# A change to a kernel

A Trainium2 kernel in raw Bass. Each change is traced through the code before it is run; then its result is given, and at the end why.

## The inputs

From the reference program:

~~~python
D_MODEL = 1024
BATCH = 1
SEQ = 256
DEPTH = 2
CHUNK = 64
Q_BLOCK = 128
SPARSE_Q_BLOCK = 64
D_MIX = D_MODEL
D_A = D_MIX // 2
D_B = D_MIX - D_A
HEAD_DIM = 64
A_HEADS = D_A // HEAD_DIM
B_HEADS = D_B // (2 * HEAD_DIM)
B_VDIM = 2 * HEAD_DIM
IDX_HEADS = 4
IDX_DIM = 64
TOPK_MAX = 256
ROPE_THETA = 500000.0
ROT_DIM = HEAD_DIM // 4
EPS = 1e-6
D_PLE = 256
NEG_INF = -1e30
D_IN = 3 * D_A + IDX_HEADS * IDX_DIM + IDX_DIM + IDX_HEADS + D_A + 4 * D_B
kernel_name = "hybrid_dsa_diffattn_sandwich_ple"
_drawn_inputs = setup_inputs
def setup_inputs(seed: int = 0) -> dict:
    key = jax.random.key(seed)
    ks = jax.random.split(key, 14)
    f32 = jnp.float32
    def nrm(k, shape, scale):
        return jax.random.normal(k, shape, f32) * scale
    return {
        "x": nrm(ks[0], (BATCH, SEQ, D_MODEL), 1.0),
        "p": nrm(ks[1], (DEPTH, BATCH, SEQ, D_PLE), 1.0),
        "pre_norm_g": 1.0 + nrm(ks[2], (DEPTH, D_MODEL), 0.02),
        "w_in": nrm(ks[3], (DEPTH, D_MODEL, D_IN), D_MODEL ** -0.5),
        "w_out": nrm(ks[4], (DEPTH, D_MIX, D_MODEL), D_MIX ** -0.5),
        "post_norm_g": 1.0 + nrm(ks[5], (DEPTH, D_MODEL), 0.02),
        "lambda_q1": nrm(ks[6], (DEPTH, HEAD_DIM), 0.1),
        "lambda_k1": nrm(ks[7], (DEPTH, HEAD_DIM), 0.1),
        "lambda_q2": nrm(ks[8], (DEPTH, HEAD_DIM), 0.1),
        "lambda_k2": nrm(ks[9], (DEPTH, HEAD_DIM), 0.1),
        "subln_g": 1.0 + nrm(ks[10], (DEPTH, B_VDIM), 0.02),
        "w_ple_gate": nrm(ks[11], (DEPTH, D_MODEL, D_MODEL), D_MODEL ** -0.5),
        "w_ple_proj": nrm(ks[12], (DEPTH, D_PLE, D_MODEL), D_PLE ** -0.5),
        "ple_norm_g": 1.0 + nrm(ks[13], (DEPTH, D_MODEL), 0.02),
    }
def setup_inputs(seed=0):
    import zlib
    import numpy as np
    out = dict(_drawn_inputs(seed))
    spreads = {}
    factors = {}
    for name, (base, spread) in spreads.items():
        noise = np.random.default_rng([zlib.crc32(name.encode()), seed]).standard_normal(out[name].shape)
        drawn = base * np.exp(spread * noise) if base else spread * noise
        out[name] = __import__('jax').numpy.asarray(drawn.astype(out[name].dtype))
    for name, factor in factors.items():
        out[name] = (out[name] * factor).astype(out[name].dtype)
    return out
~~~

## The kernel

This version passes the check below. Parts that the changes do not touch are left out, as marked.

~~~python
import math
from contextlib import ExitStack
import concourse.bass as bass
from concourse import mybir
DEPTH, SEQ, D_MODEL, D_PLE = 2, 256, 1024, 256
P = 128
NB = SEQ // P
KT = D_MODEL // P
HEAD = 64
CHUNK = 64
TOPK = min(256, SEQ // 4)
D_HALF = D_MODEL // 2
A_HEADS, B_HEADS, IDX_HEADS = 8, 4, 4
ROT = HEAD // 4
EPS = 1e-6
NEG = -1e30
INADMISSIBLE = -1e38
TAKEN = -3e38
IDX_W = IDX_HEADS * HEAD + HEAD + IDX_HEADS
N = 512
_sizes = [D_HALF, D_HALF, D_HALF, IDX_HEADS * HEAD, HEAD, IDX_HEADS, D_HALF, D_HALF, D_HALF, D_HALF, D_HALF]
_off = [sum(_sizes[:i]) for i in range(len(_sizes))]
COL = dict(QA=_off[0], KA=_off[1], VA=_off[2], IDX=_off[3], GA=_off[6], QB=_off[7], KB=_off[8], VB=_off[9],
           GB=_off[10])
KU = 2
IN_CHUNKS = ["IDX", "QB", "KB", "VB", "QA", "KA", "VA", "GA", "GB"]
UNITS = [("PLE", n, 0, KU, N) for n in range(2)]
# ... lines 28 to 31 left out
U = len(UNITS)
FIRST = {}
for _i, _u in enumerate(UNITS):
    FIRST.setdefault(_u[0], _i)
LAST_OF = {(_u[0], _u[1]): _i for _i, _u in enumerate(UNITS)}
UQ = KT // KU
B0_ORDER = [("PLE", 0), ("PLE", 1)] + [(c, 0) for c in IN_CHUNKS] + [("WO", 0), ("WO", 1), ("WG", 0), ("WG", 1)]
RAW_SLOTS, SLOTS = 5, 9
UE = KU * N
def layer_steps(L):
    out = []
    def mms(chunk, order, side):
        for i, (u, b) in enumerate(order):
            out.append(("mm", FIRST[chunk] + u, b))
            out.extend(side.get(i, ()))
    both = [(u, b) for u in range(UQ) for b in range(NB)]
    one = lambda b, n=UQ: [(u, b) for u in range(n)]
    ple = [(n, b) for n in range(2) for b in range(NB)]
    t8 = lambda src, b: [("t8", src, b, 0), ("t8", src, b, 1)]
    if L == 0:
        out += [("pT", 0), ("pre", 0, 0)]
        mms("PLE", ple, {1: t8("h", 0), 3: [("pre", 1, 0)]})
        mms("IDX", one(0), {})
    else:
        mms("PLE", ple, {0: [("ple0", 1, 1, L - 1)] + t8("h", 0), 2: [("ple1", 1, L - 1)]})
        mms("IDX", one(0), {0: [("pre", 1, L)]})
    mms("QB", one(0), {1: t8("h", 1)})
    mms("IDX", one(1), {})
    mms("QB", one(1), {1: [("TI", 0)], 2: [("D", 0)], 3: [("D", 1)]})
    mms("KB", both, {0: [("TI", 1), ("topk", 0, 0)], 1: [("T", "QB", 0), ("topk", 0, 1)], 2: [("D", 2), ("topk", 0, 2)],
                     3: [("D", 3)], 4: [("T", "QB", 1), ("topk", 0, 3)], 5: [("topk", 0, 4), ("lam",)],
                     6: [("topk", 0, 5)], 7: [("topk", 0, 6)]})
    mms("VB", both, {0: [("topk", 0, 7)], 1: [("topk", 1, 0)], 2: [("T", "KB", 0)], 3: [("S", 0)],
                     4: [("T", "KB", 1), ("R", 0)], 5: [("S", 1)], 6: [("R", 1)], 7: [("S", 2), ("PT", 0)]})
    mms("QA", both, {0: [("R", 2), ("topk", 1, 1)], 1: [("S", 3), ("PV", 0)], 2: [("hv", 0), ("R", 3)],
                     3: [("S", 4), ("hn", 0)], 4: [("R", 4), ("PT", 1)], 5: [("S", 5)], 6: [("R", 5), ("PV", 1)],
                     7: [("PT", 2), ("topk", 1, 2)]})
    mms("KA", both, {0: [("topk", 1, 3)], 1: [("PV", 2)], 2: [("T", "QA", 0), ("hv", 1), ("topk", 1, 4)], 3: [("hn", 1)],
                     4: [("T", "QA", 1)], 5: [("topk", 1, 5)], 6: [("topk", 1, 6)], 7: [("topk", 1, 7)]})
    mms("VA", both, {2: [("T", "KA", 0)], 3: [("S", 6)], 4: [("T", "KA", 1), ("R", 6)], 5: [("S", 7), ("PT", 3)],
                     6: [("S", 8), ("R", 7)], 7: [("S", 9), ("R", 8), ("PT", 4)]})
    mms("GA", both, {0: [("S", 10), ("R", 9), ("PT", 5)], 1: [("PV", 3), ("PT", 6), ("R", 10)], 2: [("S", 11), ("PV", 4)],
                     3: [("PV", 5), ("PT", 7), ("R", 11)], 4: [("PV", 6), ("PT", 8)], 5: [("PV", 7)], 6: [("PV", 8)]})
    mms("GB", one(0), {})
    mms("GB", one(1), {2: t8("y", 0)})
    mms("WO", one(0, 2 * UQ), {4: t8("y", 1) + [("post0", 0, 0)]})
    mms("WO", one(1, 2 * UQ), {0: [("post0", 0, 1)], 1: [("post1", 0)], 4: t8("x", 0) + [("post0", 1, 0)],
                               5: [("pT", L + 1)] if L + 1 < DEPTH else []})
    mms("WG", one(0, 2 * UQ), {0: [("post0", 1, 1)], 1: [("post1", 1)], 4: t8("x", 1) + [("ple0", 0, 0, L)]})
    mms("WG", one(1, 2 * UQ), {0: [("ple0", 0, 1, L)], 1: [("ple1", 0, L)],
                               3: [("pre", 0, L + 1)] if L + 1 < DEPTH else [], 4: [("ple0", 1, 0, L)]})
    if L + 1 == DEPTH:
        out += [("ple0", 1, 1, L), ("ple1", 1, L)]
    return out
def all_steps():
    steps = [(L, s) for L in range(DEPTH) for s in layer_steps(L)]
    last_use = {}
    for pos, (L, s) in enumerate(steps):
        if s[0] == "mm":
            last_use[L * U + s[1]] = pos
    splits = [[] for _ in steps]
    at = 2
    for g in range(DEPTH * U):
        at = max(at, 2 + g // 2 if g < SLOTS else last_use[g - SLOTS] + 2)
        splits[at].append(g)
    return steps, splits
def build(nc, x, p, pre_norm_g, w_in, w_out, post_norm_g, lambda_q1, lambda_k1, lambda_q2, lambda_k2, subln_g,
          w_ple_gate, w_ple_proj, ple_norm_g, rope, out):
    fp32, f32r, bf16 = mybir.dt.float32, mybir.dt.float32r, mybir.dt.bfloat16
    ALU, ACT, AX = mybir.AluOpType, mybir.ActivationFunctionType, mybir.AxisListType
    STEPS, SPLITS = all_steps()
    ctx = ExitStack()
    with ctx:
        def sb(name, shape, dt=fp32):
            return ctx.enter_context(nc.sbuf_tensor(name, shape, dt))
        def sem(name):
            return ctx.enter_context(nc.semaphore(name))
# ... lines 109 to 111 left out
        resid = sb("resid", [P, NB, D_MODEL])
        work = sb("work", [P, NB, D_MODEL])
# ... lines 114 to 121 left out
        gate = sb("gate", [P, NB, D_HALF])
        qT = [sb("qT_b", [P, 4, SEQ]), sb("qT_a", [P, 4, SEQ])]
        kT = [sb("kT_b", [P, 4, SEQ]), sb("kT_a", [P, 4, SEQ])]
        y_mix = [qT[g][:, :, :].rearrange("p j t -> p (j t)").rearrange("p (b n) -> p b n", b=NB) for g in range(2)]
        probs = sb("probs", [P, 4, N])
        pT = sb("pT", [P, 3, 4, P])
# ... lines 128 to 133 left out
        junk = sb("junk", [P, D_MODEL], bf16)
        g_pre = sb("g_pre", [P, D_MODEL])
        g_post = sb("g_post", [P, D_MODEL])
        g_ple = sb("g_ple", [P, D_MODEL])
        g_sub = sb("g_sub", [P, P])
        g_subs = sb("g_subs", [P, P])
        lam_in = sb("lam_in", [P, 4, HEAD])
        lam_prod = sb("lam_prod", [P, 2, HEAD])
        lam_s = sb("lam_s", [P, 2])
        lam_e = sb("lam_e", [P, 2])
        neg_lam = sb("neg_lam", [P, 1])
        rot_tab = sb("rot_tab", [P, NB, 2 * ROT])
# ... lines 146 to 152 left out
        row_rec = sb("row_rec", [P, 2, NB, 8])
# ... lines 154 to 156 left out
        rstd = sb("rstd", [P, 3, NB])
# ... lines 158 to 160 left out
        scale_h = sb("scale_h", [P, NB, B_HEADS])
        minus_half = sb("minus_half", [P, B_HEADS])
        proj = [ctx.enter_context(nc.psum_tensor(f"proj{i}", [P, N], fp32)) for i in range(4)]
        sc = [ctx.enter_context(nc.psum_tensor(f"sc{i}", [P, N], fp32)) for i in range(2)]
        tr = ctx.enter_context(nc.psum_tensor("tr", [P, N], fp32))
        pv = ctx.enter_context(nc.psum_tensor("pv", [P, N], fp32))
# ... lines 167 to 172 left out
        gpre_in = [sem(f"gpre_in{L}") for L in range(DEPTH)]
        rope_in, gpost_in, gple_in, small_in = (sem(n) for n in ("rope_in", "gpost_in", "gple_in", "small_in"))
        const_done = sem("const_done")
        sq_done = [sem(f"sq_done{i}") for i in range(3)]
# ... lines 177 to 180 left out
        ptr_done, p_hi_done, p_lo_done = sem("ptr_done"), sem("p_hi_done"), sem("p_lo_done")
# ... lines 182 to 187 left out
        s_done, max_done, exp_done, mix_done = (sem(n) for n in ("s_done", "max_done", "exp_done", "mix_done"))
        pv_done, pv_out = sem("pv_done"), sem("pv_out")
        sqh_done, varh_done, rstdh_done = sem("sqh_done"), sem("varh_done"), sem("rstdh_done")
        sig_done, glu_done, y_done = sem("sig_done"), sem("glu_done"), sem("y_done")
        wo_scaled, wg_sig, e_done = sem("wo_scaled"), sem("wg_sig"), sem("e_done")
        lam_sum, lam_exp, lam_done = sem("lam_sum"), sem("lam_exp"), sem("lam_done")
        dve_chain, pool_chain = sem("dve_chain"), sem("pool_chain")
        stored = sem("stored")
        def bank_of(chunk, n, b):
            if chunk == "PLE":
                return 2 * (1 - n) + b
            if chunk in ("WO", "WG"):
                return (2 if b == 0 else 0) + n
            return 2 * (IN_CHUNKS.index(chunk) % 2) + b
        def wait_sum(eng, L, chunk, n, b):
            if b == 0:
                eng.wait_ge(b0_done, L * len(B0_ORDER) + B0_ORDER.index((chunk, n)) + 1)
            else:
                eng.wait_ge(unit_used, L * U + LAST_OF[chunk, n] + 1)
        Z_ORDER = ["QB", "KB", "QA", "KA"]
        def z_view(chunk, b):
            half = Z_ORDER.index(chunk) % 2
            return work[:, b, half * N:(half + 1) * N]
        tr_steps = [s for s in layer_steps(0) if s[0] in ("TI", "T", "PT")]
        TRN = len(tr_steps)
        def tr_index(L, s):
            return L * TRN + tr_steps.index(s) + 1
        def s_task(i):
            g, r = divmod(i, 6)
            if r < 2:
                return g, 0, list(range(r, 8, 2)), P
            q, odd = divmod(r - 2, 2)
            return g, 1, [4 * q + odd, 4 * q + odd + 2], SEQ
        def pt_task(n):
            si = [0, 2, 4, 6, 7, 8, 9, 10, 11][n]
            g, b, maps, keys = s_task(si)
            return g, b, [(m // 2 if g == 0 else m, kt, si, j * keys + kt * P)
                          for j, m in enumerate(maps) for kt in range(b + 1)]
        PT_OF_S = {}
# ... lines 227 to 229 left out
        PV_GROUP = [(0, 0, [0]), (0, 1, [1, 2]), (1, 0, [3, 4]), (1, 1, [5, 6, 7, 8])]
        T8_BASE = dict(h=0, y=4, x=8)
        def t8_index(kind, b, half):
            return T8_BASE[kind] + 2 * b + half
        block = ctx.enter_context(nc.Block())
        @block.sync
        def _(sp):
            sp.dma_start(p_raw[:, :, :], p[0, 0].rearrange("(b p) d -> p b d", p=P)).then_inc(p_in[0], 16)
            for g in range(DEPTH * U):
                L, u = divmod(g, U)
                chunk, n, k0, nk, cols = UNITS[u]
                if chunk == "PLE":
                    src = w_ple_proj[L, :, n * N:(n + 1) * N]
                elif chunk == "WO":
                    src = w_out[L, k0 * P:(k0 + nk) * P, n * N:(n + 1) * N]
                elif chunk == "WG":
                    src = w_ple_gate[L, k0 * P:(k0 + nk) * P, n * N:(n + 1) * N]
                else:
                    src = w_in[L, k0 * P:(k0 + nk) * P, COL[chunk]:COL[chunk] + cols]
                if g >= RAW_SLOTS:
                    sp.wait_ge(lo_done, g - RAW_SLOTS + 1)
                sp.dma_start(raw[:, g % RAW_SLOTS, 0:nk * cols].rearrange("p (k n) -> p k n", k=nk),
                             src.rearrange("(k p) n -> p k n", p=P)).then_inc(raw_in[g % RAW_SLOTS], 16)
            for i in range(2 * NB):
                b, n = divmod(i, 2)
                sp.wait_ge(x2_done, (DEPTH - 1) * 4 + i + 1)
                sp.dma_start(out[0, b * P:(b + 1) * P, n * N:(n + 1) * N], resid[:, b, n * N:(n + 1) * N])\
                    .then_inc(stored, 16)
            sp.wait_ge(stored, 16 * 2 * NB)
        @block.gpsimd
        def _(pool):
            chain = [0]
            def link(ins):
                chain[0] += 1
                ins.then_inc(pool_chain, 1)
                pool.wait_ge(pool_chain, chain[0])
            def bcast(vec):
                return vec.partition_broadcast(P)
            def load_p(L):
                pool.dma_start(p_raw[:, :, :], p[L, 0].rearrange("(b p) d -> p b d", p=P)).then_inc(p_in[L], 16)
            def load_small(L):
                for i, v in enumerate((lambda_q1, lambda_q2, lambda_k1, lambda_k2)):
                    pool.dma_start(lam_in[:, i, :], bcast(v[L, :])).then_inc(small_in, 16)
                pool.dma_start(g_sub[:, :], bcast(subln_g[L, :])).then_inc(small_in, 16)
# ... lines 274 to 277 left out
            link(nc.gpsimd.memset(causal[:, :], 0.0))
            nc.gpsimd.memset(causal[0:CHUNK, SEQ - CHUNK:SEQ], NEG).then_inc(const_done, 1)
            link(nc.gpsimd.memset(minus_half[:, :], -0.5))
            pool.dma_start(rot_tab[:, :, :], rope.rearrange("(b p) r -> p b r", p=P)).then_inc(rope_in, 16)
            load_small(0)
            pool.dma_start(g_post[:, :], bcast(post_norm_g[0, :])).then_inc(gpost_in, 16)
            pool.dma_start(g_ple[:, :], bcast(ple_norm_g[0, :])).then_inc(gple_in, 16)
            pool.wait_ge(rope_in, 16)
            rot_user = [None]
            def rope_rows(view, heads, b, done, value):
                if rot_user[0]:
                    pool.wait_ge(*rot_user[0])
                rot_user[0] = (done, value)
                lo_half, hi_half = view[:, :, 0:ROT // 2], view[:, :, ROT // 2:ROT]
                def table(t, cols):
                    return t[:, b:b + 1, cols].to_broadcast([P, heads, cols.stop - cols.start])
                nc.gpsimd.tensor_tensor(rot_a[:, 0:heads, :], view[:, :, 0:ROT], table(cos2, slice(0, ROT)), ALU.mult)
                nc.gpsimd.tensor_tensor(rot_b[:, 0:heads, 0:ROT // 2], hi_half, table(sin2, slice(0, ROT // 2)),
                                        ALU.mult)
                link(nc.gpsimd.tensor_tensor(rot_b[:, 0:heads, ROT // 2:ROT], lo_half,
                                             table(sin2, slice(ROT // 2, ROT)), ALU.mult))
                nc.gpsimd.tensor_tensor(view[:, :, 0:ROT], rot_a[:, 0:heads, :], rot_b[:, 0:heads, :],
                                        ALU.add).then_inc(done, 1)
            def inv_sqrt(i, L, b):
                pool.wait_ge(var_done[i], L * 2 + b + 1)
                nc.gpsimd.tensor_tensor(rstd[:, i, b:b + 1], var[:, i, b:b + 1], minus_half[:, 0:1],
                                        ALU.pow).then_inc(rstd_done[i], 1)
            for pos, (L, s) in enumerate(STEPS):
                kind = s[0]
                if kind == "mm":
# ... lines 308 to 311 left out
                    if chunk == "IDX":
                        pool.wait_ge(idx_out, L * 2 + b + 1)
# ... lines 314 to 330 left out
                elif kind == "pT" and s[1] + 1 < DEPTH:
                    pool.wait_ge(ptr_done, s[1] + 1)
                    load_p(s[1] + 1)
                if kind == "t8" and s[1:] == ("h", 1, 1) and L + 1 < DEPTH:
                    pool.wait_ge(h_done, L * 2 + 2)
                    pool.dma_start(g_pre[:, :], bcast(pre_norm_g[L + 1, :])).then_inc(gpre_in[L + 1], 16)
                if kind == "post1" and s[1] == 1 and L + 1 < DEPTH:
                    pool.wait_ge(x1_done, L * 2 + 2)
                    pool.dma_start(g_post[:, :], bcast(post_norm_g[L + 1, :])).then_inc(gpost_in, 16)
                    load_small(L + 1)
                if kind == "ple1" and s[1] == 1 and s[2] + 1 < DEPTH:
                    pool.wait_ge(x2_done, s[2] * 4 + 4)
                    pool.dma_start(g_ple[:, :], bcast(ple_norm_g[s[2] + 1, :])).then_inc(gple_in, 16)
        @block.scalar
        def _(act):
            def copy(dst, src, scale=1.0):
                return nc.scalar.activation(dst, src, ACT.Copy, scale=scale)
            junk_user = [None]
            def junk_free(sem_, value):
                if junk_user[0]:
                    act.wait_ge(*junk_user[0])
                junk_user[0] = (sem_, value)
            def square_resid(L, b):
                junk_free(sq_done[0], L * 2 + b + 1)
                nc.scalar.activation(junk[:, :], resid[:, b, :], ACT.Square, scale=D_MODEL ** -0.5,
                                     accum_out=ssq[:, 0, b, 0:1]).then_inc(sq_done[0], 1)
            for b in range(NB):
                act.dma_start(resid[:, b, :], x[0, b * P:(b + 1) * P, :]).then_inc(x_in[b], 16)
                if b == 0:
                    act.dma_start(g_pre[:, :], pre_norm_g[0, :].partition_broadcast(P)).then_inc(gpre_in[0], 16)
            for pos, (L, s) in enumerate(STEPS):
                for g in SPLITS[pos]:
                    nk, cols = UNITS[g % U][3:]
                    act.wait_ge(raw_in[g % RAW_SLOTS], 16 * (g // RAW_SLOTS + 1))
                    if g >= SLOTS:
                        act.wait_ge(unit_used, g - SLOTS + 1)
# ... lines 367 to 416 left out
                elif kind == "T":
                    chunk, b = s[1:]
                    act.wait_ge(tr_done, tr_index(L, s))
                    dst = (qT if chunk[0] == "Q" else kT)[int(chunk[1] == "A")]
                    copy(dst[:, :, b * P:(b + 1) * P], tr[:, :].rearrange("p (j t) -> p j t", j=4),
                         HEAD ** -0.5 if chunk[0] == "Q" else 1.0).then_inc(tr_out, 1)
                elif kind == "D":
                    i = s[1]
# ... lines 425 to 428 left out
                elif kind == "S":
                    i = s[1]
                    g, b, maps, keys = s_task(i)
                    act.wait_ge(max_done, L * 12 + i + 1)
                    if i < 4:
                        act.wait_ge(score_done, L * 2 + i // 2 + 1)
# ... lines 435 to 450 left out
                elif kind == "PV":
                    for g, b, members in PV_GROUP:
                        if g == 0 and s[1] == members[-1]:
                            act.wait_ge(pv_done, L * 9 + members[-1] + 1)
                            act.wait_ge(mix_done, L * 3 + (1 if b == 0 else 3))
                            junk_free(sqh_done, L * 2 + b + 1)
                            for h in range(B_HEADS):
                                last = nc.scalar.activation(junk[:, h * P:(h + 1) * P], pv[:, h * P:(h + 1) * P],
                                                            ACT.Square, scale=row_rec[:, 0, b, 2 * h:2 * h + 1],
                                                            accum_out=ssq_h[:, b, h:h + 1])
                            last.then_inc(sqh_done, 1)
                elif kind == "post0":
                    b, n = s[1:]
                    junk_free(sq_done[1], L * 4 + 2 * b + n + 1)
                    wait_sum(act, L, "WO", n, b)
                    nc.scalar.activation(junk[:, 0:N], proj[bank_of("WO", n, b)][:, :], ACT.Square,
                                         scale=D_MODEL ** -0.5, accum_out=ssq[:, 1, b, n:n + 1]).then_inc(sq_done[1], 1)
                elif kind == "ple0":
                    b, n, M = s[1:]
                    wait_sum(act, M, "WG", n, b)
                    half = work[:, b, n * N:(n + 1) * N]
                    nc.scalar.activation(half, proj[bank_of("WG", n, b)][:, :], ACT.Sigmoid).then_inc(wg_sig, 1)
                    act.wait_ge(e_done, M * 4 + 2 * b + n + 1)
                    junk_free(sq_done[2], M * 4 + 2 * b + n + 1)
                    nc.scalar.activation(junk[:, 0:N], half, ACT.Square, scale=D_MODEL ** -0.5,
                                         accum_out=ssq[:, 2, b, n:n + 1]).then_inc(sq_done[2], 1)
                elif kind == "lam":
                    act.wait_ge(lam_sum, L + 1)
                    nc.scalar.activation(lam_e[:, :], lam_s[:, :], ACT.Exp).then_inc(lam_exp, 1)
        @block.vector
        def _(dve):
            chain = [0]
            def link(ins):
                chain[0] += 1
                ins.then_inc(dve_chain, 1)
                dve.wait_ge(dve_chain, chain[0])
            def lambda_of(L):
                lam_init = 0.8 - 0.6 * math.exp(-0.3 * L)
                dve.wait_ge(small_in, 16 * 5 * (L + 1))
                link(nc.vector.tensor_tensor(lam_prod[:, :, :], lam_in[:, 0:2, :], lam_in[:, 2:4, :], ALU.mult))
                nc.vector.tensor_reduce(lam_s[:, :], lam_prod[:, :, :], AX.X, ALU.add).then_inc(lam_sum, 1)
                nc.vector.tensor_scalar(g_subs[:, :], g_sub[:, :], 1.0 - lam_init, None, ALU.mult)
                dve.wait_ge(lam_exp, L + 1)
                nc.vector.tensor_scalar(neg_lam[:, :], lam_e[:, 1:2], lam_e[:, 0:1], -lam_init, ALU.subtract, ALU.add)\
                    .then_inc(lam_done, 1)
            def add_eps(i, L, b, parts):
                dve.wait_ge(sq_done[i], parts * (L * 2 + b + 1))
                if parts == 2:
                    nc.vector.tensor_scalar(var[:, i, b:b + 1], ssq[:, i, b, 0:1], ssq[:, i, b, 1:2], EPS, ALU.add,
                                            ALU.add).then_inc(var_done[i], 1)
                else:
                    nc.vector.tensor_scalar(var[:, i, b:b + 1], ssq[:, i, b, 0:1], EPS, None, ALU.add)\
                        .then_inc(var_done[i], 1)
            for pos, (L, s) in enumerate(STEPS):
                for g in SPLITS[pos]:
                    nk, cols = UNITS[g % U][3:]
                    dve.wait_ge(hi_done, g + 1)
                    nc.vector.tensor_tensor(w_lo[:, g % SLOTS, 0:nk * cols], raw[:, g % RAW_SLOTS, 0:nk * cols],
                                            w_hi[:, g % SLOTS, 0:nk * cols].bitcast(fp32), ALU.subtract)\
                        .then_inc(lo_done, 1)
                kind = s[0]
                if kind == "mm":
# ... lines 513 to 519 left out
                    nc.vector.tensor_tensor(gate[:, b, :], proj[bank_of(chunk, n, b)][:, :], gate[:, b, :], ALU.mult)\
                        .then_inc(glu_done, 1)
                    dve.wait_ge(glu_done, i)
                    dve.wait_ge(pv_out, L * 4 + 2 * g + b + 1)
                    nc.vector.tensor_tensor(y_mix[g][:, b, :], y_mix[g][:, b, :], gate[:, b, :], ALU.mult)\
                        .then_inc(y_done, 1)
# ... lines 526 to 531 left out
                elif kind == "pre":
                    b, M = s[1:]
                    add_eps(0, M, b, 1)
                    dve.wait_ge(rstd_done[0], M * 2 + b + 1)
                    dve.wait_ge(gpre_in[M], 16)
                    nc.vector.scalar_tensor_tensor(work[:, b, :], resid[:, b, :], rstd[:, 0, b:b + 1], g_pre[:, :],
                                                   ALU.mult, ALU.mult).then_inc(h_done, 1)
                elif kind == "t8":
                    i = t8_index(s[1], s[2], s[3])
# ... lines 541 to 602 left out
                elif kind == "PV":
                    for gi, (g, b, members) in enumerate(PV_GROUP):
                        if s[1] != members[-1]:
                            continue
                        if g == 1:
                            dve.wait_ge(pv_done, L * 9 + members[-1] + 1)
                            nc.vector.tensor_tensor(
                                y_mix[1][:, b, :].rearrange("p (h d) -> p h d", d=HEAD),
                                pv[:, :].rearrange("p (h d) -> p h d", d=HEAD),
                                row_rec[:, 1, b, :].unsqueeze(2).to_broadcast([P, 8, HEAD]), ALU.mult)\
# ... lines 613 to 618 left out
                elif kind == "hn":
# ... lines 620 to 624 left out
                    for h in range(B_HEADS):
                        ins = nc.vector.scalar_tensor_tensor(
                            y_mix[0][:, b, h * P:(h + 1) * P], pv[:, h * P:(h + 1) * P],
                            scale_h[:, b, h:h + 1], g_subs[:, :], ALU.mult, ALU.mult)
# ... lines 629 to 631 left out
                elif kind == "post1":
# ... lines 633 to 636 left out
                    for n in range(2):
                        nc.vector.scalar_tensor_tensor(work[:, b, n * N:(n + 1) * N],
                                                       proj[bank_of("WO", n, b)][:, :], rstd[:, 1, b:b + 1],
                                                       g_post[:, n * N:(n + 1) * N], ALU.mult, ALU.mult)\
                            .then_inc(wo_scaled, 1)
                    dve.wait_ge(wo_scaled, L * 4 + 2 * b + 2)
                    nc.vector.tensor_tensor(resid[:, b, :], resid[:, b, :], work[:, b, :], ALU.add)\
                        .then_inc(x1_done, 1)
# ... lines 645 to 661 left out
        def _(pe):
# ... lines 663 to 689 left out
            def wait_tr(L, s):
                i = tr_index(L, s)
                if i > 1:
                    pe.wait_ge(tr_out, i - 1)
            pe.wait_ge(const_done, 2)
            for pos, (L, s) in enumerate(STEPS):
# ... lines 696 to 733 left out
                elif kind == "t8":
# ... lines 735 to 746 left out
                    for j in range(4):
# ... lines 748 to 750 left out
                        elif src == "y":
                            tile = y_mix[1 - half][:, b, j * P:(j + 1) * P]
# ... lines 753 to 787 left out
                elif kind == "S":
# ... lines 789 to 800 left out
                    for j, m in enumerate(maps):
                        rows = slice((m % 2) * HEAD, (m % 2 + 1) * HEAD)
                        ps = sc[i % 2][:, j * keys:(j + 1) * keys]
                        nc.tensor.matmul(ps, qT[g][rows, m // 2, b * P:(b + 1) * P], kT[g][rows, m // 2, 0:keys],
                                         start=True, stop=False)
                        last = nc.tensor.matmul(ps, ident16[:, :], mask, start=False, stop=True)
                    last.then_inc(s_done, 1)
                elif kind == "PT":
                    n = s[1]
# ... lines 810 to 835 left out
_INS = ["x", "p", "pre_norm_g", "w_in", "w_out", "post_norm_g", "lambda_q1", "lambda_k1", "lambda_q2", "lambda_k2",
        "subln_g", "w_ple_gate", "w_ple_proj", "ple_norm_g"]
def kernel(**inputs):
# ... lines 839 to 844 left out
    for name in _INS:
        a = _np.ascontiguousarray(inputs[name])
        arrays[f"in_{name}_dram"] = a
        args.append(nc.dram_tensor(f"in_{name}_dram", a.shape, _mybir.dt.from_np(a.dtype), kind="ExternalInput").ap())
# ... lines 849 to 853 left out
    args.append(nc.dram_tensor("rope_dram", table.shape, _mybir.dt.float32, kind="ExternalInput").ap())
    args.append(nc.dram_tensor("out_0_dram", (1, SEQ, D_MODEL), _mybir.dt.float32, kind="ExternalOutput").ap())
# ... lines 856 to 859 left out
~~~

## The check

Each version is built for the chip and then run in the instruction-level simulator with its race detector on. The run must end, and the outputs must be finite and agree with the reference within bounds. A version can fail by a data race, a semaphore race, a deadlock, NaN or inf, wrong values, a read of memory that it has not written, or a refusal by the build. The simulator fills memory that was never written with NaN and refuses most reads of bytes that still belong to an earlier tile.

## Change 1, to the kernel above

~~~diff
--- before.py
+++ after.py
@@ -36,7 +36,7 @@
 LAST_OF = {(_u[0], _u[1]): _i for _i, _u in enumerate(UNITS)}
 UQ = KT // KU
 B0_ORDER = [("PLE", 0), ("PLE", 1)] + [(c, 0) for c in IN_CHUNKS] + [("WO", 0), ("WO", 1), ("WG", 0), ("WG", 1)]
-RAW_SLOTS, SLOTS = 5, 9
+RAW_SLOTS, SLOTS = 5, 11
 UE = KU * N
 def layer_steps(L):
     out = []
@@ -50,34 +50,38 @@
     t8 = lambda src, b: [("t8", src, b, 0), ("t8", src, b, 1)]
     if L == 0:
         out += [("pT", 0), ("pre", 0, 0)]
-        mms("PLE", ple, {1: t8("h", 0), 3: [("pre", 1, 0)]})
-        mms("IDX", one(0), {})
+        mms("PLE", ple, {0: [("pre", 1, 0)], 3: t8("h", 0) + t8("h", 1)})
+        mms("IDX", both, {})
+        mms("QB", both, {3: [("TI", 0)], 5: [("D", 0)], 6: [("D", 1)]})
     else:
         mms("PLE", ple, {0: [("ple0", 1, 1, L - 1)] + t8("h", 0), 2: [("ple1", 1, L - 1)]})
         mms("IDX", one(0), {0: [("pre", 1, L)]})
-    mms("QB", one(0), {1: t8("h", 1)})
-    mms("IDX", one(1), {})
-    mms("QB", one(1), {1: [("TI", 0)], 2: [("D", 0)], 3: [("D", 1)]})
-    mms("KB", both, {0: [("TI", 1), ("topk", 0, 0)], 1: [("T", "QB", 0), ("topk", 0, 1)], 2: [("D", 2), ("topk", 0, 2)],
-                     3: [("D", 3)], 4: [("T", "QB", 1), ("topk", 0, 3)], 5: [("topk", 0, 4), ("lam",)],
-                     6: [("topk", 0, 5)], 7: [("topk", 0, 6)]})
-    mms("VB", both, {0: [("topk", 0, 7)], 1: [("topk", 1, 0)], 2: [("T", "KB", 0)], 3: [("S", 0)],
-                     4: [("T", "KB", 1), ("R", 0)], 5: [("S", 1)], 6: [("R", 1)], 7: [("S", 2), ("PT", 0)]})
-    mms("QA", both, {0: [("R", 2), ("topk", 1, 1)], 1: [("S", 3), ("PV", 0)], 2: [("hv", 0), ("R", 3)],
-                     3: [("S", 4), ("hn", 0)], 4: [("R", 4), ("PT", 1)], 5: [("S", 5)], 6: [("R", 5), ("PV", 1)],
-                     7: [("PT", 2), ("topk", 1, 2)]})
-    mms("KA", both, {0: [("topk", 1, 3)], 1: [("PV", 2)], 2: [("T", "QA", 0), ("hv", 1), ("topk", 1, 4)], 3: [("hn", 1)],
-                     4: [("T", "QA", 1)], 5: [("topk", 1, 5)], 6: [("topk", 1, 6)], 7: [("topk", 1, 7)]})
-    mms("VA", both, {2: [("T", "KA", 0)], 3: [("S", 6)], 4: [("T", "KA", 1), ("R", 6)], 5: [("S", 7), ("PT", 3)],
-                     6: [("S", 8), ("R", 7)], 7: [("S", 9), ("R", 8), ("PT", 4)]})
-    mms("GA", both, {0: [("S", 10), ("R", 9), ("PT", 5)], 1: [("PV", 3), ("PT", 6), ("R", 10)], 2: [("S", 11), ("PV", 4)],
-                     3: [("PV", 5), ("PT", 7), ("R", 11)], 4: [("PV", 6), ("PT", 8)], 5: [("PV", 7)], 6: [("PV", 8)]})
+        mms("QB", one(0), {1: t8("h", 1)})
+        mms("IDX", one(1), {})
+        mms("QB", one(1), {1: [("TI", 0)], 2: [("D", 0)], 3: [("D", 1)]})
+    mid = [[] for _ in range(6 * len(both))]
+    placed = [(0, ("TI", 1)), (1, ("T", "QB", 0)), (2, ("D", 2)), (3, ("D", 3)), (4, ("T", "QB", 1)), (5, ("lam",)),
+              (10, ("T", "KB", 0)), (12, ("T", "KB", 1)), (26, ("T", "QA", 0)), (28, ("T", "QA", 1)),
+              (34, ("T", "KA", 0)), (36, ("T", "KA", 1))]
+    placed += [(i, ("S", n)) for n, i in enumerate([11, 13, 15, 17, 19, 21, 35, 36, 37, 38, 40, 42])]
+    placed += [(i, ("E", n)) for n, i in enumerate([12, 14, 16, 18, 20, 22, 36, 37, 38, 39, 41, 43])]
+    placed += [(i, ("R", n)) for n, i in enumerate([13, 15, 17, 19, 21, 23, 37, 38, 39, 40, 42, 44])]
+    placed += [(i, ("PT", n)) for n, i in enumerate([16, 20, 24, 37, 38, 40, 41, 42, 44])]
+    placed += [(i, ("PV", n)) for n, i in enumerate([17, 22, 25, 40, 41, 42, 43, 44, 46])]
+    placed += [(18, ("hv", 0)), (20, ("hn", 0)), (26, ("hv", 1)), (28, ("hn", 1))]
+    placed += [(i, ("topk", 0, r)) for r, i in enumerate([1, 2, 3, 4, 5, 6, 7, 8])]
+    placed += [(i, ("topk", 1, r)) for r, i in enumerate([10, 14, 18, 23, 25, 27, 29, 31])]
+    rank = {"E": 0, "PV": 1, "PT": 2, "T": 3, "TI": 3, "D": 3, "S": 4, "hv": 5, "hn": 6, "R": 7, "topk": 8, "lam": 9}
+    for i, step in sorted(placed, key=lambda q: (q[0], rank[q[1][0]], q[1][1:])):
+        mid[i].append(step)
+    for c, chunk in enumerate(["KB", "VB", "QA", "KA", "VA", "GA"]):
+        mms(chunk, both, dict(enumerate(mid[c * len(both):(c + 1) * len(both)])))
     mms("GB", one(0), {})
     mms("GB", one(1), {2: t8("y", 0)})
     mms("WO", one(0, 2 * UQ), {4: t8("y", 1) + [("post0", 0, 0)]})
-    mms("WO", one(1, 2 * UQ), {0: [("post0", 0, 1)], 1: [("post1", 0)], 4: t8("x", 0) + [("post0", 1, 0)],
-                               5: [("pT", L + 1)] if L + 1 < DEPTH else []})
-    mms("WG", one(0, 2 * UQ), {0: [("post0", 1, 1)], 1: [("post1", 1)], 4: t8("x", 1) + [("ple0", 0, 0, L)]})
+    mms("WO", one(1, 2 * UQ), {0: [("post0", 0, 1)], 1: [("post1", 0)], 4: [("post0", 1, 0)],
+                               5: t8("x", 0) + ([("pT", L + 1)] if L + 1 < DEPTH else [])})
+    mms("WG", one(0, 2 * UQ), {0: [("post0", 1, 1)], 1: [("post1", 1)], 4: [("ple0", 0, 0, L)], 5: t8("x", 1)})
     mms("WG", one(1, 2 * UQ), {0: [("ple0", 0, 1, L)], 1: [("ple1", 0, L)],
                                3: [("pre", 0, L + 1)] if L + 1 < DEPTH else [], 4: [("ple0", 1, 0, L)]})
     if L + 1 == DEPTH:
@@ -89,17 +93,18 @@
     for pos, (L, s) in enumerate(steps):
         if s[0] == "mm":
             last_use[L * U + s[1]] = pos
-    splits = [[] for _ in steps]
-    at = 2
+    high, low = [[] for _ in steps], [[] for _ in steps]
+    at = 0
     for g in range(DEPTH * U):
-        at = max(at, 2 + g // 2 if g < SLOTS else last_use[g - SLOTS] + 2)
-        splits[at].append(g)
-    return steps, splits
+        at = max(at, (1 + g // 2) if g < SLOTS else last_use[g - SLOTS] + 1)
+        high[at].append(g)
+        low[at + (g >= SLOTS)].append(g)
+    return steps, high, low
 def build(nc, x, p, pre_norm_g, w_in, w_out, post_norm_g, lambda_q1, lambda_k1, lambda_q2, lambda_k2, subln_g,
           w_ple_gate, w_ple_proj, ple_norm_g, rope, out):
     fp32, f32r, bf16 = mybir.dt.float32, mybir.dt.float32r, mybir.dt.bfloat16
     ALU, ACT, AX = mybir.AluOpType, mybir.ActivationFunctionType, mybir.AxisListType
-    STEPS, SPLITS = all_steps()
+    STEPS, HIGH, LOW = all_steps()
     ctx = ExitStack()
     with ctx:
         def sb(name, shape, dt=fp32):
@@ -121,8 +126,8 @@
         z_idx = v_all[:, :, 0, 0:6 * HEAD]
         gate = sb("gate", [P, NB, D_HALF])
         qT = [sb("qT_b", [P, 4, SEQ]), sb("qT_a", [P, 4, SEQ])]
-        kT = [sb("kT_b", [P, 4, SEQ]), sb("kT_a", [P, 4, SEQ])]
-        y_mix = [qT[g][:, :, :].rearrange("p j t -> p (j t)").rearrange("p (b n) -> p b n", b=NB) for g in range(2)]
+        kT = sb("kT", [P, 4, SEQ])
+        y_mix = [[qT[g][:, :, b * P:(b + 1) * P] for b in range(NB)] for g in range(2)]
         probs = sb("probs", [P, 4, N])
         pT = sb("pT", [P, 3, 4, P])
         idxT = pT[:, 0:2, :, :].rearrange("p a t q -> p (a t q)")[:, 0:3 * SEQ].rearrange("p (j t) -> p j t", j=3)
@@ -131,14 +136,10 @@
         causal = sb("causal", [P, SEQ], bf16)
         ident = sb("ident", [P, P])
         ident16 = sb("ident16", [P, P], bf16)
-        junk = sb("junk", [P, D_MODEL], bf16)
-        g_pre = sb("g_pre", [P, D_MODEL])
-        g_post = sb("g_post", [P, D_MODEL])
+        g_norm = sb("g_norm", [P, D_MODEL])
         g_ple = sb("g_ple", [P, D_MODEL])
         g_sub = sb("g_sub", [P, P])
-        g_subs = sb("g_subs", [P, P])
         lam_in = sb("lam_in", [P, 4, HEAD])
-        lam_prod = sb("lam_prod", [P, 2, HEAD])
         lam_s = sb("lam_s", [P, 2])
         lam_e = sb("lam_e", [P, 2])
         neg_lam = sb("neg_lam", [P, 1])
@@ -186,6 +187,7 @@
         dots_done, relu_done, score_done = sem("dots_done"), sem("relu_done"), sem("score_done")
         mask_done = sem("mask_done")
         s_done, max_done, exp_done, mix_done = (sem(n) for n in ("s_done", "max_done", "exp_done", "mix_done"))
+        rec_done = sem("rec_done")
         pv_done, pv_out = sem("pv_done"), sem("pv_out")
         sqh_done, varh_done, rstdh_done = sem("sqh_done"), sem("varh_done"), sem("rstdh_done")
         sig_done, glu_done, y_done = sem("sig_done"), sem("glu_done"), sem("y_done")
@@ -278,11 +280,6 @@
             link(nc.gpsimd.memset(causal[:, :], 0.0))
             nc.gpsimd.memset(causal[0:CHUNK, SEQ - CHUNK:SEQ], NEG).then_inc(const_done, 1)
             link(nc.gpsimd.memset(minus_half[:, :], -0.5))
-            pool.dma_start(rot_tab[:, :, :], rope.rearrange("(b p) r -> p b r", p=P)).then_inc(rope_in, 16)
-            load_small(0)
-            pool.dma_start(g_post[:, :], bcast(post_norm_g[0, :])).then_inc(gpost_in, 16)
-            pool.dma_start(g_ple[:, :], bcast(ple_norm_g[0, :])).then_inc(gple_in, 16)
-            pool.wait_ge(rope_in, 16)
             rot_user = [None]
             def rope_rows(view, heads, b, done, value):
                 if rot_user[0]:
@@ -310,6 +307,7 @@
                     if s[1] != LAST_OF[chunk, n]:
                         continue
                     if chunk == "IDX":
+                        pool.wait_ge(rope_in, 16)
                         pool.wait_ge(idx_out, L * 2 + b + 1)
                         rope_rows(z_idx[:, b, :].rearrange("p (h d) -> p h d", d=HEAD), 6, b, rope_idx,
                                   L * 2 + b + 1)
@@ -328,15 +326,19 @@
                     inv_sqrt(1, L, s[1])
                 elif kind == "ple1":
                     inv_sqrt(2, s[2], s[1])
-                elif kind == "pT" and s[1] + 1 < DEPTH:
-                    pool.wait_ge(ptr_done, s[1] + 1)
-                    load_p(s[1] + 1)
-                if kind == "t8" and s[1:] == ("h", 1, 1) and L + 1 < DEPTH:
+                if kind == "t8" and s[1:] == ("h", 1, 1) and L + 1 < DEPTH or kind == "pT" and 0 < s[1] < DEPTH - 1:
+                    m = L if kind == "t8" else s[1]
+                    pool.wait_ge(ptr_done, m + 1)
+                    load_p(m + 1)
+                if kind == "t8" and s[1:] == ("h", 1, 1):
                     pool.wait_ge(h_done, L * 2 + 2)
-                    pool.dma_start(g_pre[:, :], bcast(pre_norm_g[L + 1, :])).then_inc(gpre_in[L + 1], 16)
+                    pool.dma_start(g_norm[:, :], bcast(post_norm_g[L, :])).then_inc(gpost_in, 16)
+                    if L == 0:
+                        load_small(0)
+                        pool.dma_start(g_ple[:, :], bcast(ple_norm_g[0, :])).then_inc(gple_in, 16)
                 if kind == "post1" and s[1] == 1 and L + 1 < DEPTH:
                     pool.wait_ge(x1_done, L * 2 + 2)
-                    pool.dma_start(g_post[:, :], bcast(post_norm_g[L + 1, :])).then_inc(gpost_in, 16)
+                    pool.dma_start(g_norm[:, :], bcast(pre_norm_g[L + 1, :])).then_inc(gpre_in[L + 1], 16)
                     load_small(L + 1)
                 if kind == "ple1" and s[1] == 1 and s[2] + 1 < DEPTH:
                     pool.wait_ge(x2_done, s[2] * 4 + 4)
@@ -345,21 +347,16 @@
         def _(act):
             def copy(dst, src, scale=1.0):
                 return nc.scalar.activation(dst, src, ACT.Copy, scale=scale)
-            junk_user = [None]
-            def junk_free(sem_, value):
-                if junk_user[0]:
-                    act.wait_ge(*junk_user[0])
-                junk_user[0] = (sem_, value)
             def square_resid(L, b):
-                junk_free(sq_done[0], L * 2 + b + 1)
-                nc.scalar.activation(junk[:, :], resid[:, b, :], ACT.Square, scale=D_MODEL ** -0.5,
+                nc.scalar.activation(work[:, b, :], resid[:, b, :], ACT.Square, scale=D_MODEL ** -0.5,
                                      accum_out=ssq[:, 0, b, 0:1]).then_inc(sq_done[0], 1)
             for b in range(NB):
                 act.dma_start(resid[:, b, :], x[0, b * P:(b + 1) * P, :]).then_inc(x_in[b], 16)
                 if b == 0:
-                    act.dma_start(g_pre[:, :], pre_norm_g[0, :].partition_broadcast(P)).then_inc(gpre_in[0], 16)
+                    act.dma_start(rot_tab[:, :, :], rope.rearrange("(b p) r -> p b r", p=P)).then_inc(rope_in, 16)
+                    act.dma_start(g_norm[:, :], pre_norm_g[0, :].partition_broadcast(P)).then_inc(gpre_in[0], 16)
             for pos, (L, s) in enumerate(STEPS):
-                for g in SPLITS[pos]:
+                for g in HIGH[pos]:
                     nk, cols = UNITS[g % U][3:]
                     act.wait_ge(raw_in[g % RAW_SLOTS], 16 * (g // RAW_SLOTS + 1))
                     if g >= SLOTS:
@@ -417,7 +414,7 @@
                 elif kind == "T":
                     chunk, b = s[1:]
                     act.wait_ge(tr_done, tr_index(L, s))
-                    dst = (qT if chunk[0] == "Q" else kT)[int(chunk[1] == "A")]
+                    dst = qT[int(chunk[1] == "A")] if chunk[0] == "Q" else kT
                     copy(dst[:, :, b * P:(b + 1) * P], tr[:, :].rearrange("p (j t) -> p j t", j=4),
                          HEAD ** -0.5 if chunk[0] == "Q" else 1.0).then_inc(tr_out, 1)
                 elif kind == "D":
@@ -426,7 +423,7 @@
                     w = 2 * P * (i // 2 + 1)
                     nc.scalar.activation(probs[:, i, 0:w], sc[i % 2][:, 0:w], ACT.Relu, scale=HEAD ** -0.5)\
                         .then_inc(relu_done, 1)
-                elif kind == "S":
+                elif kind == "E":
                     i = s[1]
                     g, b, maps, keys = s_task(i)
                     act.wait_ge(max_done, L * 12 + i + 1)
@@ -453,17 +450,15 @@
                         if g == 0 and s[1] == members[-1]:
                             act.wait_ge(pv_done, L * 9 + members[-1] + 1)
                             act.wait_ge(mix_done, L * 3 + (1 if b == 0 else 3))
-                            junk_free(sqh_done, L * 2 + b + 1)
                             for h in range(B_HEADS):
-                                last = nc.scalar.activation(junk[:, h * P:(h + 1) * P], pv[:, h * P:(h + 1) * P],
+                                last = nc.scalar.activation(y_mix[0][b][:, h, :], pv[:, h * P:(h + 1) * P],
                                                             ACT.Square, scale=row_rec[:, 0, b, 2 * h:2 * h + 1],
                                                             accum_out=ssq_h[:, b, h:h + 1])
                             last.then_inc(sqh_done, 1)
                 elif kind == "post0":
                     b, n = s[1:]
-                    junk_free(sq_done[1], L * 4 + 2 * b + n + 1)
                     wait_sum(act, L, "WO", n, b)
-                    nc.scalar.activation(junk[:, 0:N], proj[bank_of("WO", n, b)][:, :], ACT.Square,
+                    nc.scalar.activation(work[:, b, n * N:(n + 1) * N], proj[bank_of("WO", n, b)][:, :], ACT.Square,
                                          scale=D_MODEL ** -0.5, accum_out=ssq[:, 1, b, n:n + 1]).then_inc(sq_done[1], 1)
                 elif kind == "ple0":
                     b, n, M = s[1:]
@@ -471,8 +466,9 @@
                     half = work[:, b, n * N:(n + 1) * N]
                     nc.scalar.activation(half, proj[bank_of("WG", n, b)][:, :], ACT.Sigmoid).then_inc(wg_sig, 1)
                     act.wait_ge(e_done, M * 4 + 2 * b + n + 1)
-                    junk_free(sq_done[2], M * 4 + 2 * b + n + 1)
-                    nc.scalar.activation(junk[:, 0:N], half, ACT.Square, scale=D_MODEL ** -0.5,
+                    if 2 * b + n:
+                        act.wait_ge(sq_done[2], M * 4 + 2 * b + n)
+                    nc.scalar.activation(gate[:, 1, :], half, ACT.Square, scale=D_MODEL ** -0.5,
                                          accum_out=ssq[:, 2, b, n:n + 1]).then_inc(sq_done[2], 1)
                 elif kind == "lam":
                     act.wait_ge(lam_sum, L + 1)
@@ -487,9 +483,9 @@
             def lambda_of(L):
                 lam_init = 0.8 - 0.6 * math.exp(-0.3 * L)
                 dve.wait_ge(small_in, 16 * 5 * (L + 1))
-                link(nc.vector.tensor_tensor(lam_prod[:, :, :], lam_in[:, 0:2, :], lam_in[:, 2:4, :], ALU.mult))
-                nc.vector.tensor_reduce(lam_s[:, :], lam_prod[:, :, :], AX.X, ALU.add).then_inc(lam_sum, 1)
-                nc.vector.tensor_scalar(g_subs[:, :], g_sub[:, :], 1.0 - lam_init, None, ALU.mult)
+                link(nc.vector.tensor_tensor(lam_in[:, 0:2, :], lam_in[:, 0:2, :], lam_in[:, 2:4, :], ALU.mult))
+                nc.vector.tensor_reduce(lam_s[:, :], lam_in[:, 0:2, :], AX.X, ALU.add).then_inc(lam_sum, 1)
+                nc.vector.tensor_scalar(g_sub[:, :], g_sub[:, :], 1.0 - lam_init, None, ALU.mult)
                 dve.wait_ge(lam_exp, L + 1)
                 nc.vector.tensor_scalar(neg_lam[:, :], lam_e[:, 1:2], lam_e[:, 0:1], -lam_init, ALU.subtract, ALU.add)\
                     .then_inc(lam_done, 1)
@@ -502,7 +498,7 @@
                     nc.vector.tensor_scalar(var[:, i, b:b + 1], ssq[:, i, b, 0:1], EPS, None, ALU.add)\
                         .then_inc(var_done[i], 1)
             for pos, (L, s) in enumerate(STEPS):
-                for g in SPLITS[pos]:
+                for g in LOW[pos]:
                     nk, cols = UNITS[g % U][3:]
                     dve.wait_ge(hi_done, g + 1)
                     nc.vector.tensor_tensor(w_lo[:, g % SLOTS, 0:nk * cols], raw[:, g % RAW_SLOTS, 0:nk * cols],
@@ -521,7 +517,8 @@
                         .then_inc(glu_done, 1)
                     dve.wait_ge(glu_done, i)
                     dve.wait_ge(pv_out, L * 4 + 2 * g + b + 1)
-                    nc.vector.tensor_tensor(y_mix[g][:, b, :], y_mix[g][:, b, :], gate[:, b, :], ALU.mult)\
+                    nc.vector.tensor_tensor(y_mix[g][b], y_mix[g][b],
+                                            gate[:, b, :].rearrange("p (j t) -> p j t", j=4), ALU.mult)\
                         .then_inc(y_done, 1)
                 elif kind == "pT":
                     m = s[1]
@@ -534,7 +531,7 @@
                     add_eps(0, M, b, 1)
                     dve.wait_ge(rstd_done[0], M * 2 + b + 1)
                     dve.wait_ge(gpre_in[M], 16)
-                    nc.vector.scalar_tensor_tensor(work[:, b, :], resid[:, b, :], rstd[:, 0, b:b + 1], g_pre[:, :],
+                    nc.vector.scalar_tensor_tensor(work[:, b, :], resid[:, b, :], rstd[:, 0, b:b + 1], g_norm[:, :],
                                                    ALU.mult, ALU.mult).then_inc(h_done, 1)
                 elif kind == "t8":
                     i = t8_index(s[1], s[2], s[3])
@@ -600,16 +597,20 @@
                             p2 = probs[:, i % 4, j * keys:(j + 1) * keys]
                             ins = nc.vector.scalar_tensor_tensor(p1, p2, mix_c[:, j:j + 1], p1, ALU.mult, ALU.add)
                         ins.then_inc(mix_done, 1)
+                    elif g == 1:
+                        rec.then_inc(rec_done, 1)
                 elif kind == "PV":
                     for gi, (g, b, members) in enumerate(PV_GROUP):
                         if s[1] != members[-1]:
                             continue
                         if g == 1:
                             dve.wait_ge(pv_done, L * 9 + members[-1] + 1)
+                            dve.wait_ge(rec_done, L * 6 + (2 if b == 0 else 6))
                             nc.vector.tensor_tensor(
-                                y_mix[1][:, b, :].rearrange("p (h d) -> p h d", d=HEAD),
-                                pv[:, :].rearrange("p (h d) -> p h d", d=HEAD),
-                                row_rec[:, 1, b, :].unsqueeze(2).to_broadcast([P, 8, HEAD]), ALU.mult)\
+                                y_mix[1][b].rearrange("p j (h d) -> p j h d", d=HEAD),
+                                pv[:, :].rearrange("p (j h d) -> p j h d", h=2, d=HEAD),
+                                row_rec[:, 1, b, :].rearrange("p (j h) -> p j h", h=2).unsqueeze(3)
+                                .to_broadcast([P, 4, 2, HEAD]), ALU.mult)\
                                 .then_inc(pv_out, 1)
                 elif kind == "hv":
                     b = s[1]
@@ -624,8 +625,8 @@
                                                  ALU.mult))
                     for h in range(B_HEADS):
                         ins = nc.vector.scalar_tensor_tensor(
-                            y_mix[0][:, b, h * P:(h + 1) * P], pv[:, h * P:(h + 1) * P],
-                            scale_h[:, b, h:h + 1], g_subs[:, :], ALU.mult, ALU.mult)
+                            y_mix[0][b][:, h, :], pv[:, h * P:(h + 1) * P],
+                            scale_h[:, b, h:h + 1], g_sub[:, :], ALU.mult, ALU.mult)
                     ins.then_inc(pv_out, 1)
                 elif kind == "lam":
                     lambda_of(L)
@@ -637,7 +638,7 @@
                     for n in range(2):
                         nc.vector.scalar_tensor_tensor(work[:, b, n * N:(n + 1) * N],
                                                        proj[bank_of("WO", n, b)][:, :], rstd[:, 1, b:b + 1],
-                                                       g_post[:, n * N:(n + 1) * N], ALU.mult, ALU.mult)\
+                                                       g_norm[:, n * N:(n + 1) * N], ALU.mult, ALU.mult)\
                             .then_inc(wo_scaled, 1)
                     dve.wait_ge(wo_scaled, L * 4 + 2 * b + 2)
                     nc.vector.tensor_tensor(resid[:, b, :], resid[:, b, :], work[:, b, :], ALU.add)\
@@ -749,7 +750,7 @@
                         if src == "h":
                             tile = work[:, b, k * P:(k + 1) * P]
                         elif src == "y":
-                            tile = y_mix[1 - half][:, b, j * P:(j + 1) * P]
+                            tile = y_mix[1 - half][b][:, j, :]
                         else:
                             tile = resid[:, b, k * P:(k + 1) * P]
                         last = nc.tensor.transpose(sc[half][:, j * P:(j + 1) * P], tile, ident[:, :])
@@ -801,7 +802,7 @@
                     for j, m in enumerate(maps):
                         rows = slice((m % 2) * HEAD, (m % 2 + 1) * HEAD)
                         ps = sc[i % 2][:, j * keys:(j + 1) * keys]
-                        nc.tensor.matmul(ps, qT[g][rows, m // 2, b * P:(b + 1) * P], kT[g][rows, m // 2, 0:keys],
+                        nc.tensor.matmul(ps, qT[g][rows, m // 2, b * P:(b + 1) * P], kT[rows, m // 2, 0:keys],
                                          start=True, stop=False)
                         last = nc.tensor.matmul(ps, ident16[:, :], mask, start=False, stop=True)
                     last.then_inc(s_done, 1)
~~~

### Trace

1. Hunks in order:
 - `SLOTS` 9→11.
 - Layer 0 runs `IDX` and `QB` as `both`. The middle chunks come from `placed`, with a new kind `E`.
 - `t8 x` moves one mm later.
 - `SPLITS` becomes `HIGH`/`LOW`.
 - There is one `kT`, and `y_mix[g][b]` is a column block of `qT[g]`.
 - `junk`, `g_subs` and `lam_prod` go; `g_pre` and `g_post` become `g_norm`.
 - `rec_done` is new.
 - The rope and gain DMAs move.
 - Squares write into `work`, `y_mix[0][b]` and `gate[:, 1, :]`.
 - Gating, PV, hn, t8 and S take the new views.

2. Space. If `w_hi` and `w_lo` are fp32-sized, two more slots cost 2·2·4096 = 16384 bytes. Removed: `kT` 4096, `junk` 2048, one gain 4096, `g_subs` 512 and `lam_prod` 512, which is 11264. Net growth is 5120 bytes per partition. Several tensors sit in left-out lines, so the total cannot be formed; this stays a residual risk.

3. Splits, first trips. Layer 0 positions: 0 pT, 1 pre, 2 mm(unit 0,b0), 3 pre, 4 mm(0,b1), 5 and 6 unit 1, 7–10 t8, 11–18 IDX. g=0,1 split at 1, before first use at 2. g=10 is at 6. g=11 gives max(6, 4+1)=6, low at 7. g=12 has high at 7, low at 8. g=13 waits for unit 2, last used at 12, so high 13 and low 14; its first use is far later, as it is the last KB unit.

4. Can the raw ring of 5 lock? `raw_in` for g needs `lo_done` ≥ g-4, the low of g-5. At most two units share a position, and a low lies at most one position after its high, so low of g-5 precedes high of g. Overwriting `w_hi` is closed by `act.wait_ge(unit_used, g - SLOTS + 1)`, and `w_lo` follows through `hi_done`.

5. Late splits. WG unit 3 takes the slot of WO unit 0, last used at the first mm of `WO one(1)`; WG unit 7 takes that of WO unit 4. Both precede `WG one(0)`. The next layer's IDX units take slots of WO unit 7 and WG 0–2, free early in `WG one(1)`. No circular wait appears.

6. Middle schedule. KB ends at 6/7, and T KB is at 10/12. VB ends at 14/15, PV0 at 17. QA ends at 22/23, T QA 26/28. KA ends at 30/31, T KA 34/36. VA ends at 38/39, PV3 at 40. Each T therefore follows its evacuation. Every E(i) is one index after S(i), every R(i) one after E(i). S8 at 37 reuses `sc[0]` after E6 at 36.

7. Probability slots, `i % 4`. E4 at 20 needs PT0 (si 0) at 16; E8 at 38 needs PT2 at 24; E10 at 41 needs PT3 at 37; E11 at 43 needs PT4 at 38. PT0 at 16 follows R1 at 15, PT1 at 20 follows R3 at 19, PT2 at 24 follows R5 at 23. With `pT` as three slots, PT6 at 41 needs PV3 at 40, PT7 at 42 needs PV4 at 41, PT8 at 44 needs PV5 at 42. All go forward.

8. PV bank. Group (0,1) starts at 22, after hn0 at 20. Group (1,0) starts at 40, after hn1 at 28. Group (1,1) starts at 42, after the DVE multiply of PV4 at 41. GA b=1 gating at mm 47 waits `pv_out` 4, from PV8 at 46, earlier on the same queue.

9. Does one `kT` get overwritten while group 0 reads it? S5 is at 21 and T KA 0 at 34. The scalar queue ran E5, which waits `max_done`, itself after S5, before that copy. T KA 1 writes columns 128–255 while S6 and S7 read `0:keys` with keys 128. Disjoint.

10. `y_mix[0][0]` now covers query block 0 for all j. The square writes it at PV0 after `act.wait_ge(mix_done, L * 3 + (1 if b == 0 else 3))`. The first mix needs S0 and S1, the only block-0 tasks; the third needs S5. For g=1, `pv_done` of PV4 follows S7, and PV8 follows S11. The overwrite is ordered.

11. Shapes. `y_mix[1][b]` as `p j h d` is [128,4,2,64], as are `pv` and the broadcast of `row_rec`. Head m goes to j=m//2, h=m%2, so flat column 64m+d is kept. Only `pv` is a PSUM tensor input, which the Trainium skill's PSUM page allows. The gate view is [128,4,128]. t8 reads `[:, j, :]`, the same 128 columns.

12. Is `row_rec` ready? The Trainium skill's VectorE page warns that same-engine order does not make a read-after-write safe. `dve.wait_ge(rec_done, L * 6 + (2 if b == 0 else 6))` closes it: tasks 6,7 give 2 and 6–11 give 6. The assignment of `rec` is in unprinted lines.

13. `g_norm`. Post gain loads after `h_done` L*2+2, so both pre reads are over. The next pre gain loads after `x1_done` L*2+2, so both post1 reads are over; pre waits `gpre_in[M]`. Pool does `inv_sqrt` in the same step before that wait, so post1 is not starved.

14. `lam_in` in place: `link` separates product and reduction. Reload follows `x1_done`, which lies beyond `lam_sum`, hn, `pv_out` and `y_done`. `g_sub` is scaled at 5 and first read at 20, with waited VectorE work between.

15. Square targets. `square_resid` fills `work[:, b, :]`; pre rewrites it after `add_eps` waits `sq_done`. In layer 1 its earlier user is ple1, before resid is ready. post0 fills a half of `work`; the `z_view` rows there were transposed before `tr_done`, which this queue waited for. `gate[:, 1, :]` is last read before `y_done`, and WG sums depend on it; successive squares are separated by `act.wait_ge(sq_done[2], M * 4 + 2 * b + n)`.

16. Startup. `rot_tab` is now loaded by the scalar queue; Pool waits `rope_in` 16 before the first rope. `load_p(1)` waits `ptr_done` 1. `small_in` reaches 80, then 160, the second batch issued only after the first was waited for. `wait_bank` is partly unseen; bank order by chunk is unchanged, and `both` keeps `B0_ORDER`.

17. No printed line gives a fault. The riskiest new access is the square into `y_mix[0][b]` over live queries, closed by the `mix_done` wait. Residual doubt lies in the 5120 added bytes and the unseen `rec`. The forecast is a pass.

Verdict before the run: it passes the check (chance of passing: 76 in 100).

### Result

The version passed the check.

## Why change 1 passed

A near version failed with a data race:

~~~text
RaceCondition: Single-core race (core 0)
READ(row_rec) without proper synchronization with prior op WRITE(row_rec) which is DVE instruction #143, but this READ is only synchronized with DVE instructions through #142.
Prior Instruction I-1548 : DVE Reciprocal wait:S[exp_done]>=8 out=[dt.float32@row_rec_set+17:[[32, 128], [2, 4]]] in=[dt.float32@row_sum_set+17:[[32, 128], [2, 4]]] 
Current Instruction I-1561 : DVE TensorTensor wait:S[pv_done]>=5 out=[dt.float32@qT_a_set:[[1024, 128], [256, 4], [1, 128]]] in=[dt.float32@pv_set:[[512, 128], [1, 512]], dt.float32@row_rec_set+16:[[32, 128], [1, 8], [0, 64]]] op=AluOpType.mult  update:S[pv_out]++1
~~~

From that version to this one:

~~~diff
--- before.py
+++ after.py
@@ -188,4 +188,5 @@
         mask_done = sem("mask_done")
         s_done, max_done, exp_done, mix_done = (sem(n) for n in ("s_done", "max_done", "exp_done", "mix_done"))
+        rec_done = sem("rec_done")
         pv_done, pv_out = sem("pv_done"), sem("pv_out")
         sqh_done, varh_done, rstdh_done = sem("sqh_done"), sem("varh_done"), sem("rstdh_done")
@@ -597,4 +598,6 @@
                             ins = nc.vector.scalar_tensor_tensor(p1, p2, mix_c[:, j:j + 1], p1, ALU.mult, ALU.add)
                         ins.then_inc(mix_done, 1)
+                    elif g == 1:
+                        rec.then_inc(rec_done, 1)
                 elif kind == "PV":
                     for gi, (g, b, members) in enumerate(PV_GROUP):
@@ -603,4 +606,5 @@
                         if g == 1:
                             dve.wait_ge(pv_done, L * 9 + members[-1] + 1)
+                            dve.wait_ge(rec_done, L * 6 + (2 if b == 0 else 6))
                             nc.vector.tensor_tensor(
                                 y_mix[1][b].rearrange("p j (h d) -> p j h d", d=HEAD),
~~~

The easiest place to break is the VectorE read of `row_rec` in the group-1 PV multiply.

In the near version, I-1548 (`exp_done>=8`, task 7) writes columns +17, +19, +21 and +23. I-1561 (`pv_done>=5`) reads eight columns from +16. The message says the read is synchronized only through DVE instruction #142, and the write is #143.

The new order likely explains this. At index 38, `S` (rank 4) puts task 9's maximum before R7 (rank 7). R9 waits for E9, which waits on `max_done` from before R7. S10, at index 40, is after R7, but E10 is only awaited at R10, index 42. The multiply is at index 41.

In the old lists R7 stands in `VA` 6 and S9 in `VA` 7. R9's wait, before the multiply, therefore likely covered R7. The VectorE lines of S and R are left out.

This version adds `rec.then_inc(rec_done, 1)` and `dve.wait_ge(rec_done, L * 6 + (2 if b == 0 else 6))`. Tasks 6 and 7 make 2, and tasks 6 to 11 make 6.

The deciding rule is in the message and also on the Trainium skill's VectorE page: same-engine order on VectorE does not make a read-after-write safe. That page also measured that one intervening VectorE op removes the stale read. The chip was not run.

The trace in hindsight. Step 12 decided it: it took the same-engine warning from the VectorE page and closed the read with the `rec_done` wait, counting 2 and 6 correctly. It did not work out why the new order needs that wait.

The recount agrees: 16384 - 11264 = 5120 bytes, and the split positions, schedule indices and PT/PV slots hold.

The pass settles the space doubt of step 2. It also shows that the unprinted `rec` of step 12 exists where it is used. Step 2 rested on left-out allocations, and step 16 partly on the unseen `wait_bank`.

To carry over. When a maximum, exponential and reciprocal are rescheduled, recheck each same-engine read whose order came only from a wait through another engine. Find a semaphore increment on the write, or on a later compute instruction of its engine, that the reader really waits for, or an explicit drain between the two.
